# A change to a kernel

A Trainium2 kernel in raw Bass. Each change is traced through the code before it is run; then its result is given, and at the end why.

## The inputs

From the reference program:

~~~python
D_MODEL = 1024
BATCH = 1
SEQ = 256
DEPTH = 1
MIX_WIDTH = D_MODEL
POOL_WIDTH = MIX_WIDTH // 2
POOL_WINDOWS = (2, 4, 8, 16)
N_POOL_GROUPS = len(POOL_WINDOWS)
POOL_GROUP_DIM = POOL_WIDTH // N_POOL_GROUPS
ATTN_WIDTH = MIX_WIDTH - POOL_WIDTH
HEAD_DIM = 64
N_ATTN_HEADS = ATTN_WIDTH // HEAD_DIM
DILATED_BRANCHES = ((128, 1), (512, 4), (2048, 16))
ATTN_BLOCK = 128
IN_WIDTH = POOL_WIDTH + 3 * ATTN_WIDTH
N_REL_BUCKETS = 32
REL_MAX_EXACT = N_REL_BUCKETS // 2
REL_MAX_DISTANCE = 2048
N_EXPERTS = 32
TOP_K = 4
D_EXPERT = D_MODEL
SWIGLU_LIMIT = 7.0
SWIGLU_ALPHA = 1.702
MOE_BLOCK = 128
PLE_DIM = 256
NORM_EPS = 1e-6
NEG_INF = -1e30
DEPTH_2 = 2
N_A_LAYERS = DEPTH_2 // 2
N_B_LAYERS = DEPTH_2 - N_A_LAYERS
LRU_WIDTH = D_MODEL
LRU_HEADS = 8
LRU_BLOCK = LRU_WIDTH // LRU_HEADS
CONV_WIDTH = 4
LRU_C = 8.0
ATTN_HEADS = 16
ATTN_HEAD_DIM = 64
ATTN_WIDTH_2 = ATTN_HEADS * ATTN_HEAD_DIM
Q_BLOCK = 128
PEER_HEADS = 8
PEER_NKEYS = 128
PEER_TOPK = 16
PEER_QDIM = 256
def setup_inputs(seed=0):
    out = dict(first_inputs(seed))
    for name, value in second_inputs(seed + 1).items():
        if name != "x":
            out[name + "_2"] = value
    return out
def setup_inputs(seed=0):
    import zlib
    import numpy as np
    out = dict(_drawn_inputs(seed))
    spreads = {}
    factors = {'b_gate_up': 8.0,
     'b_down': 8.0,
     'g_ple': 6.614,
     'norm_mix_2': 5.139,
     'a_b_r_2': 8.0,
     'a_b_i_2': 8.0,
     'kv_norm_2': 14.609,
     'norm_ffn_2': 35.966,
     'norm_ple_2': 64.0,
     'final_norm_2': 8.045}
    for name, (base, spread) in spreads.items():
        noise = np.random.default_rng([zlib.crc32(name.encode()), seed]).standard_normal(out[name].shape)
        drawn = base * np.exp(spread * noise) if base else spread * noise
        out[name] = __import__('jax').numpy.asarray(drawn.astype(out[name].dtype))
    for name, factor in factors.items():
        out[name] = (out[name] * factor).astype(out[name].dtype)
    return out
~~~

## The kernel

This version passes the check below. Parts that the changes do not touch are left out, as marked.

~~~python
from contextlib import ExitStack
import numpy as np
import concourse.bass as bass
import concourse.mybir as mybir
F32 = mybir.dt.float32
F32R = mybir.dt.float32r
BF16 = mybir.dt.bfloat16
I32 = mybir.dt.int32
U32 = mybir.dt.uint32
ACT = mybir.ActivationFunctionType
ALU = mybir.AluOpType
AX_X = mybir.AxisListType.X
P = 128
T = 256
D = 1024
DT = D // P
TT = T // P
W = DT * T
BANK = 512
EPS = 1e-6
NEG = -1e30
RING = 8
SLOT = 1024
HEADS1, DH = 8, 64
SPAN = 3 * P
POOL_WINDOWS = (2, 4, 8, 16)
PAD = 16
EXPERTS, TOP_K = 32, 4
CAP = 64
PASSES = T // CAP
LIMIT, ALPHA = 7.0, 1.702
MOE_COLS = 2048
GU_CHUNKS, DN_CHUNKS = DT, 4
MOE_CHUNKS = GU_CHUNKS + DN_CHUNKS
TURN_AT, SEL_AT, GATHER_AT, MIX_AT = (0, 2), 3, 4, 6
HEADS2 = 16
CONV = 4
PH, PTOP, PKEYS = 8, 16, 128
ROWS = 16
ROW = 2 * D
UNITS = TT * PH
PICKS = UNITS * PTOP
SHARE = 4
SHARES = PTOP // SHARE
DIAGS = 8
BIG = ROWS * ROW
C_IDENT, C_ONES, C_TRIU, C_NTRI, C_NONES, C_IOTA = (P * k for k in range(6))
C_INV = 6 * P
C_COLS = C_INV + 4 * PAD
PARAMS = {}
# ... lines 51 to 54 left out
P_COLS = sum(n for _, n in PARAMS.values())
def bucket(d):
    n = np.maximum(d, 1).astype(np.float32)
    large = 16 + (np.log(n / np.float32(16)) / np.float32(np.log(128)) * np.float32(16)).astype(np.int32)
    return np.where(d < 16, d, np.minimum(large, 31))
def constants():
    k, m = np.arange(P)[:, None], np.arange(P)[None, :]
    base = np.concatenate([
        k == m, np.ones((P, P)), k < m, -1.0 * (k > m), -np.ones((P, P)), np.broadcast_to(m, (P, P)),
        np.broadcast_to(np.concatenate([1.0 / np.minimum(np.arange(PAD) + 1, w) for w in POOL_WINDOWS]), (P, 4 * PAD)),
    ], axis=1).astype(np.float32)
    dist = T - 1 - np.arange(SPAN)
    reach = (dist >= 0) * ((dist <= 128).astype(int) + (dist % 4 == 0) + (dist % 16 == 0))
    mask = np.where(reach > 0, np.log(np.maximum(reach, 1)), NEG).astype(np.float32)
    hot = (bucket(np.maximum(dist, 0))[None, :] == np.arange(32)[:, None]).astype(np.float32)
    return base, np.ascontiguousarray(np.broadcast_to(mask, (P, SPAN))), hot
Y_PARTS = (("a_y0", range(0, 3)), ("a_y1", range(3, 4)), ("a_y2", range(4, 8)))
def plan():
    first, n = {}, 0
    for name, chunks in (
        ("w_in", 16), ("w_pool", 1), ("w_out", 8), ("w_router", 1), ("b_down", 1), ("proj0", 2), ("ple0", 8),
        ("a_x", 8), ("a_y0", 3), ("w_r", 1), ("a_y1", 1), ("w_i", 1), ("a_y2", 4), ("a_out", 8),
        ("wqa0", 8), ("wqb0", 2), ("keysa0", 1), ("wqc0", 6), ("keysb0", 1), ("proj1", 2), ("ple1", 8),
        ("kv", 16), ("bq", 8), ("bo", 8),
        ("wqa1", 8), ("wqb1", 2), ("keysa1", 1), ("wqc1", 6), ("keysb1", 1), ("proj2", 2), ("ple2", 8),
    ):
        first[name] = n
        n += chunks
    return first
class Tally:
    def __init__(self, eng, sem):
        self.eng, self.sem, self.n, self.turns = eng, sem, 0, 0
    def mark(self, ins):
        ins.then_inc(self.sem, 1)
        self.n += 1
        return self.n
    def wait(self, n=None):
        self.eng.wait_ge(self.sem, self.turns + (self.n if n is None else n))
    def link(self, ins):
        self.mark(ins)
        self.wait()
    def enter(self, turn, per, begin=0):
        self.turns, self.start, self.per = turn * per - begin * per, self.n, per
    def leave(self, count):
        assert self.n == self.start + self.per, (self.n - self.start, self.per)
        self.n, self.turns = self.start + self.per * count, 0
def program(nc, io, out):
    first = plan()
    with ExitStack() as ctx:
        def sb(name, shape, dt=F32):
            return ctx.enter_context(nc.sbuf_tensor(name, shape, dt))
        def sem(name):
            return ctx.enter_context(nc.semaphore(name))
# ... lines 108 to 118 left out
        ps = ctx.enter_context(nc.psum_tensor("ps", [P, 8, BANK], F32))
        toeplitz = nc.dram_tensor("toeplitz", (HEADS1, P, SPAN), F32, kind="Internal").ap()
# ... lines 121 to 123 left out
        def col(name, k=0):
            a, n = PARAMS[name]
            return par[:, a + k:a + k + 1]
        def tile(buf, c, n=T):
            return buf[:, c * n:(c + 1) * n]
        def half(bank, e):
            return ps[:, bank + e // 2, (e % 2) * T:(e % 2 + 1) * T]
# ... lines 131 to 133 left out
        attn_loaded, bias_loaded = sem("attn_loaded"), sem("bias_loaded")
        x_ready, h_ready = sem("x_ready"), sem("h_ready")
        sq_ready, ss_done, rms_ready = sem("sq_ready"), sem("ss_done"), sem("rms_ready")
        eps_ready, p_loaded = sem("eps_ready"), sem("p_loaded")
# ... lines 138 to 150 left out
        S = {n: sem(n) for n in names}
# ... lines 152 to 154 left out
        def used_through(eng, seg, chunks):
            eng.wait_ge(w_used, first[seg] + chunks)
        TAIL = MOE_CHUNKS * MOE_COLS
# ... lines 158 to 182 left out
        MW = DT * CAP
# ... lines 184 to 187 left out
        G_X, G_GU, G_Y, G_OUT = 0, 1, 3, 4
# ... lines 189 to 203 left out
        def rows(n):
            return big[:, n % ROWS * ROW:(n % ROWS + 1) * ROW]
        def diagonal(n):
            return diag_at[:, n % DIAGS * P:(n % DIAGS + 1) * P]
        def tok_bank(tt):
            return (2, 0)[tt]
        def out_bank(tt):
            return (6, 4)[tt]
        def moe_slot(k):
            return big[:, k * MOE_COLS:(k + 1) * MOE_COLS]
# ... lines 214 to 216 left out
            def free(n):
                if n >= RING:
                    sync.wait_ge(w_used, n - RING + 1)
            def load(n, src, cols=SLOT, rows=P):
                free(n)
                sync.dma_start(ring[0:rows, n % RING, 0:cols], src).then_inc(w_loaded[n % RING], 16)
            def dense(seg, w, halves=1):
                for h in range(halves):
                    for c in range(DT):
                        load(first[seg] + h * DT + c, w[c * P:(c + 1) * P, h * SLOT:(h + 1) * SLOT])
            def ple(k, p, proj, gate):
                if k:
                    sync.wait_ge(w_used, first[f"proj{k - 1}"] + 2)
                sync.dma_start(pT[:, :], p).then_inc(p_loaded, 16)
                for c in range(2):
                    load(first[f"proj{k}"] + c, proj[c * P:(c + 1) * P, :])
                dense(f"ple{k}", gate)
            def gate_up(e, n=None):
                for k in range(GU_CHUNKS):
                    if n is not None:
                        sync.wait_ge(S["gu_used"], n * GU_CHUNKS + (k + 1 - GU_CHUNKS))
                    sync.dma_start(moe_slot(k), io["w_gate_up"][e, k * P:(k + 1) * P, :]).then_inc(moe_loaded[k], 16)
            def down(e, n=None):
                for k in range(DN_CHUNKS):
                    if n is not None:
                        sync.wait_ge(S["dn_used"], n * DN_CHUNKS + (k + 1 - DN_CHUNKS))
                    src = io["w_down"][e, k * 2 * P:(k + 1) * 2 * P, :].rearrange("(s p) d -> p s d", p=P)
                    sync.dma_start(moe_slot(GU_CHUNKS + k).rearrange("p (s d) -> p s d", s=2), src)\
                        .then_inc(moe_loaded[GU_CHUNKS + k], 16)
            def expert_weights(level):
                base = EXPERTS * level
                gate_up(0, base if level else None)
                down(0, base if level else None)
                gate_up(1, base + 1)
                with sync.Fori(2, EXPERTS) as e:
                    gate_up(e, e + base)
                    down(e - 1, e + (base - 1))
                down(EXPERTS - 1, base + EXPERTS - 1)
# ... lines 255 to 300 left out
        def _(pe):
            def chunk(n):
                pe.wait_ge(w_loaded[n % RING], 16 * (n // RING + 1))
                return ring[:, n % RING, :]
            def sum_squares(k):
                for j in range(4):
                    pe.wait_ge(sq_ready, 4 * k + j + 1)
                    for c in (2 * j, 2 * j + 1):
                        last = pe.matmul(ps[:, 7, 0:T], ones, tile(mT, c), start=(c == 0), stop=(c == DT - 1))
                last.then_inc(ss_done, 1)
            def dense(n, src, bank, ready=None, at=0, between=None, cs=range(DT)):
                for c in cs:
                    if ready is not None:
                        pe.wait_ge(ready, at + c + 1)
                    w = chunk(n + c - cs[0])
                    for e in range(DT):
                        last = pe.matmul(half(bank, e), w[:, e * P:(e + 1) * P], src(c),
                                         start=(c == 0 and e % 2 == 0), stop=(c == DT - 1), skip_group_check=True)
                    last.then_inc(w_used, 1)
                    if between:
                        between(c)
            def token_major(n, src, ready, at, cols, outs):
                for c in range(DT):
                    pe.wait_ge(ready, at + c + 1)
                    w = chunk(n + c)
                    for tt in range(TT):
                        for k, o in enumerate(outs[tt]):
                            last = pe.matmul(o, tile(src, c)[:, tt * P:(tt + 1) * P],
                                             w[:, cols + k * BANK:cols + (k + 1) * BANK],
                                             start=(c == 0), stop=(c == DT - 1), skip_group_check=True)
                    last.then_inc(w_used, 1)
            hsrc = lambda c: tile(hT, c)
            msrc = lambda c: tile(mT, c)
            pe.wait_ge(con_loaded, 16)
            sum_squares(0)
            pe.wait_ge(attn_loaded, 48)
            def bias_row(h):
                pe.wait_ge(S["rb_ready"], h + 1)
                if h >= 2:
                    pe.wait_ge(S["row_ready"], h - 1)
                pe.matmul(ps[:, 4 + h % 2, 0:SPAN], rb[:, h * P:(h + 1) * P], hot, start=True, stop=True)\
                    .then_inc(S["row_done"], 1)
            dense(first["w_in"], hsrc, 0, h_ready, 0, between=bias_row)
            pe.wait_ge(S["row_ready"], HEADS1)
            pe.wait_ge(rms_ready, 1)
            for c in range(DT):
                w = chunk(first["w_in"] + DT + c)
                for e in range(4):
                    pe.matmul(half(4, e), w[:, e * P:(e + 1) * P], hsrc(c),
                              start=(c == 0 and e % 2 == 0), stop=(c == DT - 1), skip_group_check=True)
                for tt in range(TT):
                    last = pe.matmul(ps[:, 6 + tt, :], hsrc(c)[:, tt * P:(tt + 1) * P], w[:, BANK:2 * BANK],
                                     start=(c == 0), stop=(c == DT - 1), skip_group_check=True)
                last.then_inc(w_used, 1)
            def scores(h):
                lo = 64 * (h % 2)
                q, k = tile(q1, h // 2), tile(k1, h // 2)
                if h == 0:
                    pe.wait_ge(S["qk_ready"], 4)
                    pe.wait_ge(S["u_copied"], 4)
                if h >= 2:
                    pe.wait_ge(S["prob_ready"], h - 1)
                pe.matmul(ps[:, h % 2, 0:P], q[lo:lo + DH, 0:P], k[lo:lo + DH, 0:P], start=True, stop=True)
                pe.matmul(ps[:, h % 2, P:SPAN], q[lo:lo + DH, P:T], k[lo:lo + DH, 0:T], start=True, stop=True)\
                    .then_inc(S["score_done"], 1)
            def turn(h):
                pe.wait_ge(S["prob_ready"], h + 1)
                if h >= 2:
                    pe.wait_ge(S["pt_ready"], h - 1)
                for b in range(3):
                    last = pe.transpose(ps[:, 2 + h % 2, b * P:(b + 1) * P], prob[h % 2][:, b * P:(b + 1) * P], ident)
                last.then_inc(S["pt_done"], 1)
            def values(h):
                lo = 64 * (h % 2)
                if h == 0:
                    pe.wait_ge(S["v_ready"], 2)
                pe.wait_ge(S["pt_ready"], h + 1)
                if h >= 4:
                    pe.wait_ge(S["mix_ready"], h - 3)
                o = ps[lo:lo + DH, 4 + (h // 2) % 2, 0:T]
                v = [v1[:, tt * BANK + h * DH:tt * BANK + (h + 1) * DH] for tt in range(TT)]
                pt = probT[h % 2]
                pe.matmul(o[:, 0:P], v[0], pt[:, 0:P], start=True, stop=True)
                pe.matmul(o[:, P:T], v[0], pt[:, P:2 * P], start=True, stop=False)
                pe.matmul(o[:, P:T], v[1], pt[:, 2 * P:SPAN], start=False, stop=True).then_inc(S["pv_done"], 1)
            for s in range(HEADS1 + 2):
                if s < HEADS1:
                    scores(s)
                if 1 <= s <= HEADS1:
                    turn(s - 1)
                if s >= 2:
                    values(s - 2)
            w = chunk(first["w_pool"])
            pe.wait_ge(S["v_ready"], 2)
            for g in range(4):
                pe.wait_ge(S["pooled_ready"], g + 1)
                last = pe.matmul(half(6, g), w[:, g * P:(g + 1) * P], upad[:, g * (PAD + T) + PAD:(g + 1) * (PAD + T)],
                                 start=True, stop=True)
            last.then_inc(w_used, 1)
            pe.wait_ge(S["mix_ready"], HEADS1 + 4)
            dense(first["w_out"], msrc, 0)
            sum_squares(1)
            pe.wait_ge(h_ready, 2 * DT)
            w = chunk(first["w_router"])
            for tt in range(TT):
                for c in range(DT):
                    last = pe.matmul(ps[:, 4, tt * EXPERTS:(tt + 1) * EXPERTS], tile(hT, c)[:, tt * P:(tt + 1) * P],
                                     w[:, c * EXPERTS:(c + 1) * EXPERTS], start=(c == 0), stop=(c == DT - 1))
            last.then_inc(w_used, 1)
            for tt in range(TT):
                for c in range(DT):
                    last = pe.transpose(ps[:, 2 * tt + c // 4, (c % 4) * P:(c % 4 + 1) * P],
                                        tile(hT, c)[:, tt * P:(tt + 1) * P], ident)
                last.then_inc(S["htok_done"], 1)
            pe.wait_ge(S["mask_ready"], 2)
            pe.matmul(ps[:, 5, 0:32], triu, r_mask[:, 0:32], start=True, stop=True)
            pe.matmul(ps[:, 5, 32:64], triu, r_mask[:, 32:64], start=True, stop=False)
            pe.matmul(ps[:, 5, 32:64], ones, r_mask[:, 0:32], start=False, stop=True)
            pe.matmul(ps[:, 5, 64:96], ones, r_mask[:, 0:32], start=True, stop=False)
            pe.matmul(ps[:, 5, 64:96], ones, r_mask[:, 32:64], start=False, stop=True).then_inc(S["rank_done"], 1)
            pe.wait_ge(S["gmat_in"], 2)
            for tt in range(TT):
                last = pe.transpose(ps[0:32, 6, tt * P:(tt + 1) * P], r_gmat[:, tt * 32:(tt + 1) * 32], ident)
            last.then_inc(S["gmat_done"], 1)
            def expert_pass(level):
                base = EXPERTS * level
                def gather(e):
                    pe.wait_ge(S["sel_ready"], e + base + 1)
                    for c in range(DT):
                        for tt in range(TT):
                            last = pe.matmul(ps[:, G_X, c * CAP:(c + 1) * CAP],
                                             mT[:, tt * D + c * P:tt * D + (c + 1) * P],
                                             m_sel[:, tt * CAP:(tt + 1) * CAP], start=(tt == 0), stop=(tt == TT - 1))
                    last.then_inc(S["gathered"], 1)
                def side_by_side(bank, blocks, o, w, start, stop):
                    for b in range(blocks):
                        for side in range(2):
                            at = (side * blocks + b) * BANK
                            last = pe.matmul(ps[side * CAP:(side + 1) * CAP, bank + b, :], o, w[:, at:at + BANK],
                                             start=start, stop=stop, skip_group_check=True)
                    return last
                def gate_up(n, c):
                    pe.wait_ge(moe_loaded[c], n * 16 + 16)
                    side_by_side(G_GU, 2, m_x[:, c * CAP:(c + 1) * CAP], moe_slot(c), c == 0, c == DT - 1)\
                        .then_inc(S["gu_used"], 1)
                def turn(n, b):
                    if b == 0:
                        pe.wait_ge(S["gu_copied_act"], n + 1)
                        pe.wait_ge(S["gu_copied_dve"], n + 1)
                    if level or not isinstance(n, int) or n + b > 0:
                        pe.wait_ge(S["taken"], n * 2 + b)
                    for f in range(4 * b, 4 * b + 4):
                        last = pe.transpose(ps[:, G_X, (f % 4) * P:(f % 4 + 1) * P], m_gu[:, f * P:(f + 1) * P], ident)
                    last.then_inc(S["turned"], 1)
                def turn_gates(n):
                    pe.wait_ge(S["gates_ready"], n + 1)
                    pe.wait_ge(S["ytok_ready"], n + 1)
                    for tt in range(TT):
                        last = pe.transpose(ps[:, G_Y, tt * P:(tt + 1) * P], m_gate[:, tt * P:(tt + 1) * P], ident)
                    last.then_inc(S["gates_turned"], 1)
                def mix(n):
                    pe.wait_ge(S["ytok_ready"], n + 1)
                    pe.wait_ge(S["gates_copied"], n + 1)
                    for c in range(DT // 2):
                        for side in range(2):
                            at = slice(side * CAP, (side + 1) * CAP)
                            last = pe.matmul(half(G_OUT, side * DT // 2 + c), m_y[at, c * P:(c + 1) * P], m_gateT[at, :],
                                             start=False, stop=True, skip_group_check=True)
                    last.then_inc(S["mixed"], 1)
                def down(n):
                    if level or not isinstance(n, int) or n > 0:
                        pe.wait_ge(S["ytok_ready"], n)
                        pe.wait_ge(S["gates_copied"], n)
                    for k in range(DN_CHUNKS):
                        pe.wait_ge(moe_loaded[GU_CHUNKS + k], n * 16 + 16)
                        pe.wait_ge(S["hid_ready"], n * 2 + (1 + k // 2))
                        w = moe_slot(GU_CHUNKS + k)
                        for s in range(2):
                            f = 2 * k + s
                            last = side_by_side(G_Y, 1, m_h[:, f * CAP:(f + 1) * CAP], w[:, s * D:(s + 1) * D],
                                                f == 0, f == DT - 1)
                        last.then_inc(S["dn_used"], 1)
                def expert(e, turns=True, mixes=True, gathers=True):
                    n = e + base
                    pe.wait_ge(S["xg_ready"], n + 1)
                    if turns:
                        pe.wait_ge(S["gu_copied_act"], n)
                        pe.wait_ge(S["gu_copied_dve"], n)
                    for c in range(DT):
                        gate_up(n, c)
                        for b in range(2):
                            if c == TURN_AT[b] and turns:
                                turn(n - 1, b)
                        if c == SEL_AT and mixes:
                            turn_gates(n - 2)
                        if c == GATHER_AT and gathers:
                            if turns:
                                pe.wait_ge(S["taken"], n * 2)
                            gather(e + 1)
                        if c == MIX_AT and mixes:
                            mix(n - 2)
                    if turns:
                        down(n - 1)
                if level == 0:
                    pe.wait_ge(S["htok_ready"], 4)
                    pe.wait_ge(S["gmat_ready"], 1)
                gather(0)
                if level == 0:
                    w = chunk(first["b_down"])
                    for c in range(DT):
                        last = pe.matmul(half(G_OUT, c), w[0:EXPERTS, c * P:(c + 1) * P], r_gmatT, start=(c % 2 == 0),
                                         stop=False, skip_group_check=True)
                    last.then_inc(w_used, 1)
                expert(0, turns=False, mixes=False)
                expert(1, mixes=False)
                with pe.Fori(2, EXPERTS - 1) as e:
                    expert(e)
                expert(EXPERTS - 1, gathers=False)
                end = base + EXPERTS
                turn(end - 1, 0)
                turn(end - 1, 1)
                turn_gates(end - 2)
                mix(end - 2)
                down(end - 1)
                turn_gates(end - 1)
                mix(end - 1)
            expert_pass(0)
            count = pe.value_load(r_cnt, min_val=0, max_val=T)
            with ExitStack() as nest:
                for level in range(1, PASSES):
                    nest.enter_context(pe.If(count > CAP * level))
                    expert_pass(level)
            def ple(k, norm, reads):
                pe.wait_ge(x_ready, 4 * (norm - 1) + 4)
                n = first[f"proj{k}"]
                pe.wait_ge(p_loaded, 16 * (k + 1))
                for c in range(2):
                    w = chunk(n + c)
                    for e in range(DT):
                        last = pe.matmul(half(0, e), w[:, e * P:(e + 1) * P], tile(pT, c),
                                         start=(c == 0 and e % 2 == 0), stop=(c == 1), skip_group_check=True)
                    last.then_inc(w_used, 1)
                    if c == 0:
                        sum_squares(norm)
                dense(first[f"ple{k}"], hsrc, 4, h_ready, DT * reads)
            ple(0, 2, 2)
            sum_squares(3)
            sum_squares(4)
            dense(first["a_x"], hsrc, 0, h_ready, 3 * DT)
            for k, (seg, cs) in enumerate(Y_PARTS):
                dense(first[seg], hsrc, 4, cs=cs)
                if k < 2:
                    w = chunk(first[("w_r", "w_i")[k]])
                    if k == 0:
                        pe.wait_ge(S["conv_ready"], DT)
                    else:
                        pe.wait_ge(S["ri_ready"], DT)
                    for h in range(DT):
                        last = pe.matmul(half(0, h), w[:, h * P:(h + 1) * P], tile(lru[0], h), start=True, stop=True)
                    last.then_inc(w_used, 1)
            pe.wait_ge(S["ri_ready"], 2 * DT)
            dense(first["a_out"], msrc, 0, S["gated_ready"], 0)
            def peer(L, norm, at):
                sum_squares(norm)
                dense(first[f"wqa{L}"], hsrc, 0, h_ready, at)
                dense(first[f"wqb{L}"], hsrc, 4, cs=range(0, 2))
                def scores(z):
                    keys = chunk(first[f"keys{'ab'[z]}{L}"])
                    pe.wait_ge(S["pq_ready"], 8 * L + 4 * z + 4)
                    for tt in range(TT):
                        for hp in range(8):
                            last = pe.matmul(ps[:, 4 * z + 2 * tt + hp // 4, (hp % 4) * P:(hp % 4 + 1) * P],
                                             tile(pq, 8 * z + hp)[:, tt * P:(tt + 1) * P],
                                             keys[:, hp * P:(hp + 1) * P], start=True, stop=True)
                    last.then_inc(w_used, 1)
                def tokens(tt):
                    for c in range(DT):
                        last = pe.transpose(ps[:, tok_bank(tt) + c // 4, (c % 4) * P:(c % 4 + 1) * P],
                                            tile(hT, c)[:, tt * P:(tt + 1) * P], ident)
                    last.then_inc(S["tok_ready"], 1)
                def unit(n):
                    tt = n // PH
                    for k in range(n * PTOP, (n + 1) * PTOP):
                        pe.wait_ge(S["diags_ready"], PICKS * L + k + 1)
                        for z in range(2):
                            last = pe.matmul(ps[:, out_bank(tt) + z, :], diagonal(k),
                                             rows(k)[:, D + z * BANK:D + (z + 1) * BANK],
                                             start=(k % (PH * PTOP) == 0), stop=((k + 1) % (PH * PTOP) == 0),
                                             skip_group_check=True)
                        last.then_inc(S["rows_used"], 1)
                def turn_out(tt):
                    for z in range(2):
                        pe.wait_ge(S["out_copied"], 4 * L + 2 * tt + z + 1)
                        for c in range(4 * z, 4 * z + 4):
                            last = pe.transpose(ps[:, (2, 6)[tt] + z, c % 4 * P:(c % 4 + 1) * P],
                                                hT[:, tt * D + c * P:tt * D + (c + 1) * P], ident)
                        last.then_inc(S["out_turned"], 1)
                scores(0)
                dense(first[f"wqc{L}"], hsrc, 4, cs=range(2, DT))
                pe.wait_ge(S["scores_kept"], 4 * L + 2)
                tokens(0)
                scores(1)
                for n in range(UNITS):
                    if n == PH - 2:
                        pe.wait_ge(S["idx_ready"], UNITS * L + PH // 2)
                        tokens(1)
                    unit(n)
                    if n == PH:
                        turn_out(0)
                turn_out(1)
            peer(0, 5, 4 * DT)
            ple(1, 6, 5)
            sum_squares(7)
            dense(first["kv"], hsrc, 0, h_ready, 6 * DT)
            token_major(first["kv"] + DT, hT, h_ready, 6 * DT, 0,
                        [[ps[:, 4 + 2 * tt + k, :] for k in range(2)] for tt in range(TT)])
            pe.wait_ge(S["k2_ready"], 4)
            dense(first["bq"], msrc, 0, h_ready, 7 * DT)
            def logits(h):
                lo = 64 * (h % 2)
                q, k = tile(q2, h // 2), tile(k2, h // 2)
                if h == 0:
                    pe.wait_ge(S["q2_ready"], 4)
                    pe.wait_ge(S["v2_ready"], 4)
                if h >= 4:
                    pe.wait_ge(S["z_used"], h - 3)
                z = ps[:, h % 4, 0:SPAN]
                pe.matmul(z[:, 0:T], k[lo:lo + DH, 0:P], q[lo:lo + DH, 0:T], start=True, stop=True)
                pe.matmul(z[:, T:SPAN], k[lo:lo + DH, P:T], q[lo:lo + DH, P:T], start=True, stop=True)\
                    .then_inc(S["z_done"], 1)
            def suffix(h):
                g = h % 4
                pe.wait_ge(S["spm_ready"], h + 1)
                if h >= 2:
                    pe.wait_ge(S["arg_ready"], h - 1)
                r = ps[:, 4 + h % 2, 0:SPAN]
                pe.matmul(r[:, 0:P], ntri, st[8 + g][:, 0:P], start=True, stop=True)
                pe.matmul(r[:, P:T], ntri, st[4 + g][:, P:T], start=True, stop=False)
                pe.matmul(r[:, P:T], nones, st[8 + g][:, T:SPAN], start=False, stop=True)
                pe.matmul(r[:, T:SPAN], ntri, st[8 + g][:, T:SPAN], start=True, stop=True).then_inc(S["rc_done"], 1)
            def heads_out(h):
                lo, g = 64 * (h % 2), h % 4
                pe.wait_ge(S["a_ready"], h + 1)
                if h >= 4:
                    pe.wait_ge(S["o_ready"], h - 3)
                o = ps[lo:lo + DH, 6 + (h // 2) % 2, 0:T]
                v = [v2[:, tt * D + h * DH:tt * D + (h + 1) * DH] for tt in range(TT)]
                a = st[12 + g]
                pe.matmul(o[:, 0:P], v[0], a[:, 0:P], start=True, stop=True)
                pe.matmul(o[:, P:T], v[0], a[:, P:T], start=True, stop=False)
                pe.matmul(o[:, P:T], v[1], a[:, T:SPAN], start=False, stop=True).then_inc(S["o_done"], 1)
            for h in range(4):
                logits(h)
            for g in range(HEADS2 // 4):
                for h in range(4 * g, 4 * g + 4):
                    if g < HEADS2 // 4 - 1:
                        logits(h + 4)
                    if g >= 1:
                        heads_out(h - 4)
                for h in range(4 * g, 4 * g + 4):
                    suffix(h)
            for h in range(HEADS2 - 4, HEADS2):
                heads_out(h)
            pe.wait_ge(S["o_ready"], HEADS2)
            dense(first["bo"], msrc, 0)
            peer(1, 8, 8 * DT)
            ple(2, 9, 9)
            sum_squares(10)
        @block.scalar
        def _(act):
            step = Tally(act, act_step)
            def squares(k):
                if k == 0:
                    act.wait_ge(x_loaded, 16)
                for j in range(4):
                    if k:
                        act.wait_ge(x_ready, 4 * (k - 1) + j + 1)
                    act.activation(tile(mT, j, 512), tile(xT, j, 512), ACT.Square).then_inc(sq_ready, 1)
                act.wait_ge(ss_done, k + 1)
                act.activation(rs[:, 0:T], ps[:, 7, 0:T], ACT.Sqrt, scale=1.0 / D, bias=eps[:, :])\
                    .then_inc(rms_ready, 1)
            act.wait_ge(eps_ready, 1)
            squares(0)
            used_through(act, "w_in", 8)
            for g in range(4):
                act.copy(upad[:, g * (PAD + T) + PAD:(g + 1) * (PAD + T)], half(0, g)).then_inc(S["u_copied"], 1)
            for b in range(2):
                act.copy(tile(q1, b, 512), ps[:, 2 + b, :]).then_inc(S["qk_ready"], 1)
            used_through(act, "w_in", 16)
            for b in range(2):
                act.copy(tile(k1, b, 512), ps[:, 4 + b, :]).then_inc(S["qk_ready"], 1)
            def exps(h):
                act.wait_ge(S["biased"], h + 1)
                n = stat1[:, 6 * (h % 8):6 * (h % 8) + 6]
                p = prob[h % 2]
                act.activation(p[:, 0:P], p[:, 0:P], ACT.Exp, bias=n[:, 0:1], accum_out=n[:, 2:3])
                act.activation(p[:, P:SPAN], p[:, P:SPAN], ACT.Exp, bias=n[:, 1:2], accum_out=n[:, 3:4])\
                    .then_inc(S["prob_exp"], 1)
            def copy_pt(h):
                act.wait_ge(S["pt_done"], h + 1)
                if h >= 2:
                    act.wait_ge(S["pv_done"], h - 1)
                act.copy(probT[h % 2], ps[:, 2 + h % 2, 0:SPAN]).then_inc(S["pt_ready"], 1)
            def copy_o(h):
                lo = 64 * (h % 2)
                act.wait_ge(S["pv_done"], h + 1)
                if h == 0:
                    for k in range(2):
                        act.wait_ge(row_stored[k], 16 * (HEADS1 // 2))
                act.copy(tile(mT, 4 + h // 2)[lo:lo + DH, :], ps[lo:lo + DH, 4 + (h // 2) % 2, 0:T])\
                    .then_inc(S["mix_ready"], 1)
            for s in range(HEADS1 + 2):
                if s < HEADS1:
                    exps(s)
                if 1 <= s <= HEADS1:
                    copy_pt(s - 1)
                if s >= 2:
                    copy_o(s - 2)
            used_through(act, "w_pool", 1)
            for g in range(4):
                act.activation(tile(mT, g), half(6, g), ACT.Copy, scale=col("pool_scale", g)).then_inc(S["mix_ready"], 1)
            squares(1)
            for tt in range(TT):
                act.wait_ge(S["htok_done"], tt + 1)
                for b in range(2):
                    act.copy(mT[:, tt * D + b * BANK:tt * D + (b + 1) * BANK], ps[:, 2 * tt + b, :])\
                        .then_inc(S["htok_ready"], 1)
            for tt in range(TT):
                act.wait_ge(S["neg_top"], tt + 1)
                act.activation(r_exp[:, tt * 4:tt * 4 + 4], r_max[:, tt * 8:tt * 8 + 4], ACT.Exp,
                               bias=r_nmax[:, tt:tt + 1], accum_out=r_sum[:, tt:tt + 1]).then_inc(S["gate_exp"], 1)
            def expert_pass(level):
                base = EXPERTS * level
                def gathered(n):
                    act.wait_ge(S["gathered"], n + 1)
                    act.copy(m_x, ps[:, G_X, :]).then_inc(S["xg_ready"], 1)
                def outputs(n):
                    act.wait_ge(S["dn_used"], n * DN_CHUNKS + DN_CHUNKS)
                    if level or not isinstance(n, int) or n > 0:
                        act.wait_ge(S["mixed"], n)
                    act.copy(m_y, ps[:, G_Y, :]).then_inc(S["ytok_ready"], 1)
                def gates_out(n):
                    act.wait_ge(S["gates_turned"], n + 1)
                    if level or not isinstance(n, int) or n > 0:
                        act.wait_ge(S["mixed"], n)
                    act.copy(m_gateT, ps[:, G_Y, 0:T]).then_inc(S["gates_copied"], 1)
                def sigmoids(n):
                    for b in range(2):
                        act.wait_ge(S["sig_in"], n * 2 + (b + 1))
                        act.activation(tile(m_sig, b, 256), tile(m_g, b, 256), ACT.Sigmoid, scale=ALPHA)\
                            .then_inc(S["sig_ready"], 1)
                def gate_up_out(n):
                    act.wait_ge(S["gu_used"], n * GU_CHUNKS + GU_CHUNKS)
                    if level or not isinstance(n, int) or n > 0:
                        act.wait_ge(S["turned"], n * 2)
                    act.copy(tile(m_gu, 0, BANK), ps[:, G_GU, :]).then_inc(S["gu_copied_act"], 1)
                def expert(e, turns=True, mixes=True, gathers=True):
                    n = e + base
                    if mixes:
                        outputs(n - 2)
                    if turns:
                        sigmoids(n - 1)
                    if mixes:
                        gates_out(n - 2)
                    gate_up_out(n)
                    if gathers:
                        gathered(n + 1)
                gathered(base)
                expert(0, turns=False, mixes=False)
                expert(1, mixes=False)
                with act.Fori(2, EXPERTS - 1) as e:
                    expert(e)
                expert(EXPERTS - 1, gathers=False)
                end = base + EXPERTS
                outputs(end - 2)
                sigmoids(end - 1)
                gates_out(end - 2)
                outputs(end - 1)
                gates_out(end - 1)
# ... lines 780 to 782 left out
            with ExitStack() as nest:
                for level in range(1, PASSES):
                    nest.enter_context(act.If(count > CAP * level))
                    expert_pass(level)
            def ple(k, norm):
                squares(norm)
                used_through(act, f"ple{k}", 8)
                for b in range(4):
                    act.activation(tile(mT, b, 512), ps[:, 4 + b, :], ACT.Sigmoid).then_inc(S["gate_ready"], 1)
# ... lines 792 to 811 left out
            for b in range(4):
                act.activation(tile(lru[1], b, 512), ps[:, 4 + b, :], ACT.Gelu_apprx_tanh).then_inc(S["yg_ready"], 1)
            def peer(L, norm):
                squares(norm)
                def queries(z):
                    for b in range(4):
                        act.copy(pq[:, (4 * z + b) * BANK:(4 * z + b + 1) * BANK], ps[:, 4 * z + b, :])\
                            .then_inc(S["pq_ready"], 1)
                def keep(z):
                    used_through(act, f"keys{'ab'[z]}{L}", 1)
                    for b in range(2):
                        act.copy(tile(mT, 2 * z + b, BANK), ps[:, 4 * z + 2 + b, :]).then_inc(S["scores_kept"], 1)
                def exps(n):
                    act.wait_ge(S["cv_ready"], UNITS * L + n + 1)
                    e = cv[:, n * PTOP:(n + 1) * PTOP]
                    act.activation(e, e, ACT.Exp, bias=p_nmax[:, n:n + 1], accum_out=p_sum[:, n:n + 1])\
                        .then_inc(S["cv_exp"], 1)
                def gelu(n, g):
                    k = n * PTOP + g * SHARE
                    act.wait_ge(S["dots_ready"], SHARES * (UNITS * L + n) + g + 1)
                    act.activation(acts[:, k:k + SHARE], dots[:, k:k + SHARE], ACT.Gelu_apprx_tanh)\
                        .then_inc(S["gelu_ready"], 1)
                def diagonals(n, g):
                    act.wait_ge(S["coef_ready"], SHARES * (UNITS * L + n) + g + 1)
                    for k in range(n * PTOP + g * SHARE, n * PTOP + (g + 1) * SHARE):
                        if PICKS * L + k >= DIAGS:
                            act.wait_ge(S["rows_used"], PICKS * L + k + 1 - DIAGS)
                        act.activation(diagonal(k), ident, ACT.Copy, scale=coef[:, k:k + 1])\
                            .then_inc(S["diags_ready"], 1)
# ... lines 841 to 873 left out
            def softplus_in(g):
                for h in range(4 * g, 4 * g + 4):
                    a = st[h % 4]
                    act.wait_ge(S["z_done"], h + 1)
                    step.link(act.activation(a, ps[:, h % 4, 0:SPAN], ACT.Abs))
                    step.mark(act.activation(a, a, ACT.Exp, scale=-1.0))
                step.wait()
                for h in range(4 * g, 4 * g + 4):
                    if h >= 4:
                        act.wait_ge(S["spm_ready"], h - 3)
                    act.activation(st[16 + h % 4], st[h % 4], ACT.Ln, bias=1.0).then_inc(S["a_exp"], 1)
            def outputs(g):
                for h in range(4 * g, 4 * g + 4):
                    lo = 64 * (h % 2)
                    act.wait_ge(S["o_done"], h + 1)
                    act.copy(tile(mT, h // 2)[lo:lo + DH, :], ps[lo:lo + DH, 6 + (h // 2) % 2, 0:T])\
                        .then_inc(S["o_ready"], 1)
# ... lines 891 to 906 left out
        def _(dve):
            step = Tally(dve, dve_step)
            link, mark = step.link, step.mark
            def norm(k, gains, dsts=(hT,), sem_=h_ready):
                dve.wait_ge(rms_ready, k + 1)
                link(dve.reciprocal(rs[:, T:2 * T], rs[:, 0:T]))
                for dst, (name, at) in zip(dsts, gains):
                    for c in range(DT):
                        dve.scalar_tensor_tensor(tile(dst, c), tile(xT, c), col(name, at + c), rs[:, T:2 * T],
                                                 op0=ALU.mult, op1=ALU.mult).then_inc(sem_, 1)
            def add_to_x(seg, chunks):
                used_through(dve, seg, chunks)
                for b in range(4):
                    dve.tensor_tensor(tile(xT, b, 512), ps[:, b, :], tile(xT, b, 512), ALU.add).then_inc(x_ready, 1)
            dve.memset(eps[:, :], EPS).then_inc(eps_ready, 1)
            dve.wait_ge(attn_loaded, 48)
# ... lines 923 to 929 left out
            dve.wait_ge(par_loaded, 16)
            norm(0, [("g_mix", 0)])
            dve.wait_ge(h_ready, DT)
            for h in range(HEADS1):
# ... lines 934 to 941 left out
            E = PAD + T
# ... lines 943 to 954 left out
            def biased(h):
                dve.wait_ge(S["score_done"], h + 1)
                dve.wait_ge(S["toep_loaded"], 32 * HEADS1)
                if h >= 2:
                    dve.wait_ge(S["pt_done"], h - 1)
                n = stat1[:, 6 * h:6 * h + 6]
                p = prob[h % 2]
                link(dve.scalar_tensor_tensor(p, ps[:, h % 2, 0:SPAN], DH ** -0.5, toep[:, h * SPAN:(h + 1) * SPAN],
                                              op0=ALU.mult, op1=ALU.add))
                mark(dve.tensor_reduce(n[:, 4:5], p[:, 0:P], AX_X, ALU.max))
                link(dve.tensor_reduce(n[:, 5:6], p[:, P:SPAN], AX_X, ALU.max))
                dve.tensor_scalar(n[:, 0:2], n[:, 4:6], -1.0, None, ALU.mult).then_inc(S["biased"], 1)
            def normalised(h):
                n = stat1[:, 6 * h:6 * h + 6]
                p = prob[h % 2]
                dve.wait_ge(S["prob_exp"], h + 1)
                link(dve.reciprocal(n[:, 4:6], n[:, 2:4]))
                link(dve.tensor_scalar(p[:, 0:P], p[:, 0:P], n[:, 4:5], None, ALU.mult))
                dve.tensor_scalar(p[:, P:SPAN], p[:, P:SPAN], n[:, 5:6], None, ALU.mult).then_inc(S["prob_ready"], 1)
# ... lines 974 to 978 left out
            add_to_x("w_out", 8)
            norm(1, [("g_ffn", 0)])
            used_through(dve, "w_router", 1)
            dve.wait_ge(bias_loaded, 32)
# ... lines 983 to 1038 left out
                def select(e):
                    n = e + base
                    if level or not isinstance(e, int) or e > 0:
                        dve.wait_ge(S["gathered"], n)
                    for tt in range(TT):
                        ins = dve.tensor_scalar(m_sel[:, tt * CAP:(tt + 1) * CAP], iota[:, 0:CAP],
                                                float(level * CAP + 1), r_rank1[:, bass.ds(e + tt * EXPERTS, 1)],
                                                ALU.add, ALU.is_equal)
                    ins.then_inc(S["sel_ready"], 1)
# ... lines 1048 to 1065 left out
                def gate_up_out(n):
                    dve.wait_ge(S["gu_used"], n * GU_CHUNKS + GU_CHUNKS)
                    if level or not isinstance(n, int) or n > 0:
                        dve.wait_ge(S["turned"], n * 2)
                    dve.tensor_copy(tile(m_gu, 1, BANK), ps[:, G_GU + 1, :]).then_inc(S["gu_copied_dve"], 1)
# ... lines 1071 to 1101 left out
            for b in range(4):
                dve.tensor_tensor(tile(xT, b, 512), ps[:, G_OUT + b, :], tile(xT, b, 512), ALU.add).then_inc(x_ready, 1)
            def ple(k, norm_no, gain):
                norm(norm_no, [gain])
                for b in range(4):
                    dve.wait_ge(S["gate_ready"], 4 * k + b + 1)
                    link(dve.tensor_tensor(tile(mT, b, 512), ps[:, b, :], tile(mT, b, 512), ALU.mult))
                    dve.tensor_tensor(tile(xT, b, 512), tile(mT, b, 512), tile(xT, b, 512), ALU.add).then_inc(x_ready, 1)
            ple(0, 2, ("g_ple", 0))
            dve.wait_ge(rms_ready, 4)
            link(dve.reciprocal(rs[:, T:2 * T], rs[:, 0:T]))
            for c in range(DT):
                ins = dve.scalar_tensor_tensor(tile(xT, c), tile(xT, c), col("g_final", c), rs[:, T:2 * T],
                                               op0=ALU.mult, op1=ALU.mult)
                if c % 2:
                    ins.then_inc(x_ready, 1)
            norm(4, [("norm_mix", 0)])
            lam = par[:, PARAMS["lam"][0]:PARAMS["lam"][0] + DT]
            link(dve.tensor_scalar(sp[:, 16:24], lam, -1.0, None, ALU.mult))
# ... lines 1121 to 1171 left out
            def top16(vals, idx, src, tmp):
                link(dve.max(vals[:, 0:8], src))
                mark(dve.max_index(idx[:, 0:8], vals[:, 0:8], src))
                link(dve.match_replace(tmp, vals[:, 0:8], src, -3e38))
                link(dve.max(vals[:, 8:16], tmp))
                link(dve.max_index(idx[:, 8:16], vals[:, 8:16], tmp))
            def peer(L, norm_no, gain):
                norm(norm_no, [gain])
                def best_keys(n, half_):
                    tt, hp = n // PH, 2 * (n % PH) + half_
                    used_through(dve, f"keys{'ab'[hp // 8]}{L}", 1)
                    if tt:
                        dve.wait_ge(S["scores_kept"], 4 * L + 2 * (hp // 8) + 2)
                        src = mT[:, hp * P:(hp + 1) * P]
                    else:
                        src = ps[:, hp // 8 * 4 + hp % 8 // 4, (hp % 4) * P:(hp % 4 + 1) * P]
                    at = slice(half_ * PTOP, (half_ + 1) * PTOP)
                    top16(sv[:, at], si[:, at], src, p_tmp)
                def best_pairs(n):
                    vals = cv[:, n * PTOP:(n + 1) * PTOP]
                    mark(dve.tensor_copy(sif, si))
                    a = sv[:, 0:PTOP].unsqueeze(2).broadcast_to((P, PTOP, PTOP))
                    b = sv[:, PTOP:2 * PTOP].unsqueeze(1).broadcast_to((P, PTOP, PTOP))
                    link(dve.tensor_tensor(cand.rearrange("p (a b) -> p a b", a=PTOP), a, b, ALU.add))
                    top16(vals, ci, cand, cand2)
                    dve.tensor_scalar(p_nmax[:, n:n + 1], vals[:, 0:1], -1.0, None, ALU.mult).then_inc(S["cv_ready"], 1)
# ... lines 1198 to 1213 left out
                def share_dots(n, g):
                    tt = n // PH
                    if g == 0 and n % PH == 0:
                        dve.wait_ge(S["tok_ready"], 2 * L + tt + 1)
                    tok = ps[:, tok_bank(tt):tok_bank(tt) + 2, :].rearrange("p b d -> p (b d)")
                    for k in range(n * PTOP + g * SHARE, n * PTOP + (g + 1) * SHARE):
                        dve.wait_ge(rows_loaded[k % ROWS], 16 * (PICKS // ROWS * L + k // ROWS + 1))
                        u = rows(k)[:, 0:D]
                        ins = dve.scalar_tensor_tensor(u, u, 1.0, tok, op0=ALU.mult, op1=ALU.mult,
                                                       accum_out=dots[:, k:k + 1])
                    ins.then_inc(S["dots_ready"], 1)
                def share_coef(n, g):
                    k = n * PTOP + g * SHARE
                    dve.wait_ge(S["gelu_ready"], SHARES * (UNITS * L + n) + g + 1)
                    dve.scalar_tensor_tensor(coef[:, k:k + SHARE], acts[:, k:k + SHARE], p_rec[:, n:n + 1],
                                             cv[:, k:k + SHARE], op0=ALU.mult, op1=ALU.mult)\
                        .then_inc(S["coef_ready"], 1)
                def add_out(tt):
                    x3 = xT[:, :].rearrange("p (c t) -> p c t", t=T)
                    for z in range(2):
                        dve.wait_ge(S["out_turned"], 4 * L + 2 * tt + z + 1)
                        x = x3[:, 4 * z:4 * z + 4, tt * P:(tt + 1) * P]
                        ins = dve.tensor_tensor(x, ps[:, (2, 6)[tt] + z, :].rearrange("p (c t) -> p c t", t=P), x, ALU.add)
                        if tt:
                            ins.then_inc(x_ready, 2)
                def choose(n, piece):
                    if piece < 2:
                        best_keys(n, piece)
                    elif piece == 2:
                        best_pairs(n)
                    else:
                        rows_of(n)
# ... lines 1246 to 1261 left out
            ple(1, 6, ("norm_ple", 0))
            norm(7, [("kv_norm", 0), ("norm_mix", DT)], (hT, mT))
            used_through(dve, "kv", 16)
            for b in range(4):
# ... lines 1266 to 1268 left out
            def softplus(h):
                dve.wait_ge(S["a_exp"], h + 1)
                if h >= 4:
                    dve.wait_ge(S["rc_done"], h - 3)
                link(dve.scalar_tensor_tensor(st[4 + h % 4], ps[:, h % 4, 0:SPAN], 0.0, st[16 + h % 4],
                                              op0=ALU.max, op1=ALU.add))
                dve.tensor_tensor(diag(st[8 + h % 4]), diag(st[4 + h % 4]), mask2, ALU.mult)\
                    .then_inc(S["spm_ready"], 1)
                if h >= 8:
                    dve.wait_ge(S["w_exp"], h - 7)
                dve.tensor_tensor(st[20 + h % 8], ps[:, h % 4, 0:SPAN], st[4 + h % 4], ALU.subtract)\
                    .then_inc(S["z_used"], 1)
            def exponent(h):
                dve.wait_ge(S["z_used"], h + 1)
                dve.wait_ge(S["rc_done"], h + 1)
                dve.tensor_tensor(st[20 + h % 8], ps[:, 4 + h % 2, 0:SPAN], st[20 + h % 8], ALU.add)\
                    .then_inc(S["arg_ready"], 1)
# ... lines 1286 to 1295 left out
            ple(2, 9, ("norm_ple", DT))
            norm(10, [("final", 0)], (mT,), S["out_ready"])
        @block.gpsimd
        def _(pool):
# ... lines 1300 to 1309 left out
            def peer(L):
                for n in range(UNITS):
                    pool.wait_ge(S["idx_ready"], UNITS * L + n + 1)
                    for k in range(n * PTOP, (n + 1) * PTOP):
                        if k >= ROWS:
                            pool.wait_ge(S["rows_used"], PICKS * L + k + 1 - ROWS)
                        elif k == ROWS - 2:
                            used_through(pool, f"keysb{L}", 1)
                        pool.indirect_dma_start(out=rows(k), out_offset=None, in_=io[f"uv{L}"],
                                                in_offset=bass.IndirectOffsetOnAxis(ap=rows_at[:, k:k + 1], axis=0))\
                            .then_inc(rows_loaded[k % ROWS], 16)
# ... lines 1321 to 1327 left out
def kernel(**inputs):
# ... lines 1329 to 1331 left out
    def cols(v):
        v = v.reshape(-1, v.shape[-1] // P, P)
        return v.transpose(2, 0, 1).reshape(P, -1)
    def t_form(v):
        return v.reshape(T, -1, P).transpose(2, 1, 0).reshape(P, -1)
# ... lines 1337 to 1371 left out
    io = {k: nc.dram_tensor(f"in_{k}", v.shape, mybir.dt.from_np(v.dtype), kind="ExternalInput").ap()
          for k, v in arrays.items()}
    out = nc.dram_tensor("out", (P, W), F32, kind="ExternalOutput").ap()
# ... lines 1375 to 1379 left out
~~~

## The check

Each version is built for the chip and then run in the instruction-level simulator with its race detector on. The run must end, and the outputs must be finite and agree with the reference within bounds. A version can fail by a data race, a semaphore race, a deadlock, NaN or inf, wrong values, a read of memory that it has not written, or a refusal by the build. The simulator fills memory that was never written with NaN and refuses most reads of bytes that still belong to an earlier tile.

## Change 1, to the kernel above

~~~diff
--- before.py
+++ after.py
@@ -531,7 +531,6 @@
                     nest.enter_context(pe.If(count > CAP * level))
                     expert_pass(level)
             def ple(k, norm, reads):
-                pe.wait_ge(x_ready, 4 * (norm - 1) + 4)
                 n = first[f"proj{k}"]
                 pe.wait_ge(p_loaded, 16 * (k + 1))
                 for c in range(2):
@@ -540,8 +539,7 @@
                         last = pe.matmul(half(0, e), w[:, e * P:(e + 1) * P], tile(pT, c),
                                          start=(c == 0 and e % 2 == 0), stop=(c == 1), skip_group_check=True)
                     last.then_inc(w_used, 1)
-                    if c == 0:
-                        sum_squares(norm)
+                sum_squares(norm)
                 dense(first[f"ple{k}"], hsrc, 4, h_ready, DT * reads)
             ple(0, 2, 2)
             sum_squares(3)
~~~

### Trace

1. The hunks in order.
   - Hunk 1 drops `pe.wait_ge(x_ready, 4 * (norm - 1) + 4)` at the head of the PE's `ple`, called with norm 2, 6 and 9 (x_ready 8, 24, 36).
   - Hunk 2 takes `sum_squares(norm)` out of the chunk loop, so that it runs after chunk 1 instead of between chunks 0 and 1. It touches PSUM bank 7, columns 0 to 255, and the semaphores `sq_ready` and `ss_done`.

2. How often does the moved call run? Before, `if c == 0` gave one call. Now it stands at loop level outside the `for`, again one call. `ss_done` still rises once per norm, so ACT's `act.wait_ge(ss_done, k + 1)` counts the same: 3 for norm 2.

3. Can the move make a cycle? The second projection chunk needs `w_loaded`, and the sync queue's `free(n)` asks only for `w_used` of chunks RING earlier. Those were released by earlier PE work, so chunk 1 does not depend on the norm. The gate chunks still wait on `h_ready`, after the norm. No cycle appears.

4. Do the projection writes for norm 2 hit live banks? They write `half(0, e)`, banks 0 to 3. In the expert pass those are G_X = 0, G_GU = 1 and 2, G_Y = 3. Bank 3 is last read by `act.copy(m_gateT, ps[:, G_Y, 0:T])`, and `mix(end - 1)` waits for `gates_copied` and `ytok_ready`. Banks 1 and 2 are released by `gu_copied_act` and `gu_copied_dve`, awaited in `turn(end - 1, 0)`. Bank 0's last DVE reader is in the left-out hidden code. `down(end - 1)` waits `hid_ready` up to `n * 2 + 2`, but the exact increment is not printed. Nothing shown breaks here.

5. What else did the removed wait cover for norm 2? DVE ends the experts with `for b in range(4)`, where `dve.tensor_tensor(..., ps[:, G_OUT + b, :], ...)` increments x_ready. G_OUT is 4, so b = 0, 1, 2, 3 read banks 4, 5, 6, 7. After w_out x_ready stands at 4, so these four give 5, 6, 7, 8. The old wait for 8 meant that bank 7 had been read before PE went on.

6. Does `sum_squares(2)` restore that order by itself? Its first trip, j = 0, waits `sq_ready` 4 * 2 + 0 + 1 = 9. ACT reaches that with `act.wait_ge(x_ready, 4 * (k - 1) + j + 1)`, which is 5 for k = 2, j = 0. So the chain proves only that b = 0, the read of bank 4, has completed.
   - After 9, PE issues `pe.matmul(ps[:, 7, 0:T], ones, tile(mT, 0), start=True, ...)`.
   - The middle trips j = 1, 2 prove x_ready 6 and 7, banks 5 and 6.
   - Only j = 3 (`sq_ready` 12, x_ready 8) proves that bank 7 was read. By then six matmuls have written to it.

7. Might another wait between the projection and bank 7 close it? The waits are `p_loaded`, a DMA into pT, and `w_loaded` for two ring slots. Neither is incremented by DVE or follows its reads of bank 7. The projection's running time may separate them in practice, but no semaphore does. The first matmul of the norm overwrites columns 0 to 255 of bank 7 while DVE's b = 3 add may still have to read the expert output there. The Trainium skill's PSUM page also says that a TensorE write and a VectorE read on the same bank and quadrant at once raise a collision, with no hardware arbitration.

8. Norm 6 has the same shape. `turn_out(1)` transposes into banks 6 and 7; `add_out(1)` reads bank 6 with z = 0, then bank 7 with z = 1, each adding 2. x_ready goes 20 to 22 to 24. `squares(6)` at j = 0 needs 21, met by z = 0 alone, so bank 7 may be unread when the norm starts there. `add_out(0)` reads banks 2 and 3, and the projection now writes them with no x_ready wait; where that call sits is left out. Norm 9 repeats this with z = 1 again on bank 7.

9. Other uses of `sum_squares` after `ple` (norms 3, 4, 7, 10) do not lean on the removed wait: the preceding multiplies in DVE's `ple` read banks 0 to 3 only, as `ps[:, b, :]`.

10. Weighing: the moved call alone is harmless, and counts balance without deadlock. The removed wait leaves bank 7's write in `sum_squares(2)` unordered against DVE's read of `G_OUT + 3`. That absence of order holds on every schedule and is met first, before the repeats at norms 6 and 9. Wrong sums would be only a possible consequence of timing. The forecast is a data race on PSUM.

Verdict before the run: it fails with a data race (chance of passing: 5 in 100).

### Result

The version failed with a data race.

~~~text
PsumBankConflict: PSUM bank conflict (core 0): PE WRITE(ps) and the earlier DVE READ(ps) both use PSUM bank 7, partitions 0-31, and nothing orders them: the earlier instruction is DVE instruction #763 and engine PE is only synchronized with DVE instructions through #760.
Prior Instruction I-10178 : DVE TensorTensor out=[dt.float32@xT_set+1536:[[2048, 128], [1, 512]]] in=[dt.float32@ps_set+3584:[[4096, 128], [1, 512]], dt.float32@xT_set+1536:[[2048, 128], [1, 512]]] op=AluOpType.add  update:S[x_ready]++1
Current Instruction I-3372 :  PE Matmult wait:S[sq_ready]>=9 out=[dt.float32@ps_set+3584:[[4096, 128], [1, 256]]] in=[dt.float32@mT_set:[[2048, 128], [1, 256]], dt.float32@con_set+128:[[832, 128], [1, 128]]] start_tensor_calc=True stop_tensor_calc=False tile_size=(128, 128) tile_position=(0, 0) 
~~~

## Trying a fix

Steps 5 and 6 found it: DVE #763 is the b = 3 add on bank 7, while `sq_ready` >= 9 reaches only #760, b = 0. The removed wait is needed before `sum_squares(norm)`, after both chunks; there it serves norms 2, 6 and 9.

~~~diff
--- before.py
+++ after.py
@@ -540,4 +540,5 @@
                                          start=(c == 0 and e % 2 == 0), stop=(c == 1), skip_group_check=True)
                     last.then_inc(w_used, 1)
+                pe.wait_ge(x_ready, 4 * (norm - 1) + 4)
                 sum_squares(norm)
                 dense(first[f"ple{k}"], hsrc, 4, h_ready, DT * reads)
~~~

Waiting for `x_ready` 8, 24 and 36 puts every DVE add on bank 7 before its overwrite. These counts need nothing from the projection, so no deadlock arises. The projection still starts without the wait: norm 2 got past it in the failing run, but at norms 6 and 9 its writes to banks 2 and 3 rely on `add_out(0)` being ordered by the later units, whose left-out call is likely early enough. A pass is likely. Chance of passing: 88 in 100.

The patched version passed the check.

The run confirms that the moved call needs only this wait back: no race, deadlock or miscount remained, though the patched version was not run on a chip. The patch cures the fault. It gives up part of the change, the removal of the wait, but the projection still starts ahead of it. Placing `add_out(0)` was a guess at left-out lines; the pass shows only that the simulator found order there.

## Why change 1 failed

The check asks for an order between any two engines on one bank and 32-partition quadrant; a wait on a chain proves only what is ordered before the link it waits for. The head wait protected these lines.

On a chip the first link can pass early: two adds, 691 ns each as measured for 512 fp32 elements, still precede the bank 7 read, against about 0.6 µs for one ACT square. The 16 projection matmuls may cover the gap; nothing guarantees it (not run).

The trace in hindsight. The forecast of the trace was right, and step 6 decided it.

Recounted, these hold: `x_ready` 5 to 8, six matmuls before `sq_ready` 12, and 21 against 22 at norm 6.

Step 4 (bank 0's reader) and step 8 (place of `add_out(0)`) left doubts on left-out lines. The patched version still runs the projection ahead of the `x_ready` wait, so the simulator found order there; which left-out lines give that order is not shown. It also keeps the moved `sum_squares`, which bears out steps 2 and 3. The failures that step 8 expects at norms 6 and 9 were not reached by a run; the restored wait for 24 and 36 covers both.

To carry over. When a full-count wait is removed because a later chain seems to imply it, compute what the first link of that chain proves: here `sq_ready` 9 implied one of four adds, while the first matmul wrote the bank that the fourth add reads.
